# A change to a kernel

A Trainium2 kernel in raw Bass. Each change is traced through the code before it is run; then its result is given, and at the end why.

## The inputs

From the reference program:

~~~python
D_MODEL = 1024
BATCH = 1
SEQ = 2048
DEPTH = 1
DEC_BATCH = 1
DEC_SEQ = 64
PAST_LEN = 1024
CHUNK = 64
D_CONV = 1024
CONV_W = 31
N_HEADS = 16
N_KV_HEADS = 4
HEAD_DIM = 64
GROUP = N_HEADS // N_KV_HEADS
D_ATTN = N_HEADS * HEAD_DIM
IDX_HEADS = 8
IDX_DIM = 64
TOPK_MAX = 256
N_BUCKETS = 32
MAX_DIST = 128
Q_BLOCK = 128
EPS = 1e-6
SPLITS = (2 * D_CONV, D_CONV, D_ATTN, N_KV_HEADS * HEAD_DIM, N_KV_HEADS * HEAD_DIM, D_ATTN,
          IDX_HEADS * IDX_DIM, IDX_DIM, IDX_HEADS, 2 * D_MODEL)
D_IN = 2 * D_CONV + D_CONV + 2 * D_ATTN + 2 * N_KV_HEADS * HEAD_DIM + IDX_HEADS * IDX_DIM + IDX_DIM + IDX_HEADS + 2 * D_MODEL
kernel_name = 'hybrid_conformer_dsa_stream_step'
_drawn_inputs = setup_inputs
def setup_inputs(seed: int = 0) -> dict:
    key = jax.random.key(seed)
    ks = jax.random.split(key, 22)
    def n(k, shape, s):
        return jax.random.normal(k, shape, jnp.float32) * s
    return {
        'x_prompt': n(ks[0], (BATCH, SEQ, D_MODEL), 1.0),
        'x_sample': n(ks[1], (DEC_BATCH, DEC_SEQ, D_MODEL), 1.0),
        'c_prompt': n(ks[2], (BATCH, D_MODEL), 1.0),
        'c_sample': n(ks[3], (DEC_BATCH, D_MODEL), 1.0),
        'cache_k': n(ks[4], (DEPTH, DEC_BATCH, PAST_LEN, N_KV_HEADS, HEAD_DIM), 1.0),
        'cache_v': n(ks[5], (DEPTH, DEC_BATCH, PAST_LEN, N_KV_HEADS, HEAD_DIM), 1.0),
        'cache_kidx': n(ks[6], (DEPTH, DEC_BATCH, PAST_LEN, IDX_DIM), 1.0),
        'state_conv': n(ks[7], (DEPTH, DEC_BATCH, CONV_W - 1, D_CONV), 0.5),
        'rel_bias': n(ks[8], (N_BUCKETS, N_HEADS), 0.5),
        'ada_w': n(ks[9], (DEPTH, D_MODEL, 3 * D_MODEL), D_MODEL ** -0.5),
        'ada_b': n(ks[10], (DEPTH, 3 * D_MODEL), 0.02),
        'norm_pre': 1.0 + n(ks[11], (DEPTH, D_MODEL), 0.05),
        'norm_post': 1.0 + n(ks[12], (DEPTH, D_MODEL), 0.05),
        'w_in': n(ks[13], (DEPTH, D_MODEL, D_IN), D_MODEL ** -0.5),
        'conv_w': n(ks[14], (DEPTH, CONV_W, D_CONV), CONV_W ** -0.5),
        'conv_b': n(ks[15], (DEPTH, D_CONV), 0.02),
        'conv_ln_g': 1.0 + n(ks[16], (DEPTH, D_CONV), 0.05),
        'conv_ln_b': n(ks[17], (DEPTH, D_CONV), 0.02),
        'w_conv_out': n(ks[18], (DEPTH, D_CONV, D_MODEL), D_CONV ** -0.5),
        'w_attn_out': n(ks[19], (DEPTH, D_ATTN, D_MODEL), D_ATTN ** -0.5),
        'w_out': n(ks[20], (DEPTH, D_MODEL, D_MODEL), D_MODEL ** -0.5),
    }
def setup_inputs(seed=0):
    import zlib
    import numpy as np
    out = dict(_drawn_inputs(seed))
    spreads = {}
    factors = {'conv_b': 3.937, 'conv_ln_b': 5.993}
    for name, (base, spread) in spreads.items():
        noise = np.random.default_rng([zlib.crc32(name.encode()), seed]).standard_normal(out[name].shape)
        drawn = base * np.exp(spread * noise) if base else spread * noise
        out[name] = __import__('jax').numpy.asarray(drawn.astype(out[name].dtype))
    for name, factor in factors.items():
        out[name] = (out[name] * factor).astype(out[name].dtype)
    return out
~~~

## The kernel

This version passes the check below. Parts that the changes do not touch are left out, as marked.

~~~python
import math
from contextlib import ExitStack
import numpy as np
import concourse.bass as bass
from concourse import mybir
F32 = mybir.dt.float32
F32R = mybir.dt.float32r
BF16 = mybir.dt.bfloat16
F16 = mybir.dt.float16
I32 = mybir.dt.int32
ALU = mybir.AluOpType
ACT = mybir.ActivationFunctionType
AX = mybir.AxisListType
ds = bass.ds
P = 128
D = 1024
KC = D // P
SEQ, DEC, PAST = 2048, 64, 1024
T = SEQ + DEC
NT = SEQ // P
CHUNK = 64
CONV_W = 31
STATE = CONV_W - 1
# ... lines 24 to 29 left out
KEYS = SEQ + PAST + DEC
# ... lines 31 to 39 left out
ROWW = 2 * KV * HD + HD + IH
# ... lines 41 to 46 left out
MASKPAD = 64
KPAD = KEYS + MASKPAD
W = T // 2
R_CONV, R_GPRE, R_GPOST, R_LNG, R_LNB, R_CONVB, R_ADAB, R_C, R_STATE = 0, 31, 32, 33, 34, 35, 36, 39, 41
# ... lines 51 to 72 left out
class Memory:
    def __init__(self, nc, ctx):
        self.nc, self.ctx = nc, ctx
        sb = lambda n, s, d=F32: ctx.enter_context(nc.sbuf_tensor(n, s, d))
        self.ident = sb("ident", [P, P])
# ... lines 78 to 80 left out
        self.vecs = sb("vecs", [P, KC, NROWS])
        self.mod = sb("mod", [P, 3, KC, 2])
        self.mod_a = sb("mod_a", [P, KC, 2])
        self.gate_g = sb("gate_g", [P, KC, 2])
        self.rstd = sb("rstd", [P, NT + 1])
        self.wi = sb("wi", [P, NT + 1, IH])
        self.psum = [ctx.enter_context(nc.psum_tensor(f"psum{i}", [P, 2048], F32)) for i in range(2)]
# ... lines 88 to 97 stand in the diff
        held = []
        def clear():
            self.nc.clear_and_free_semaphores(held)
            self.nc.all_engine_barrier()
        def sem(name):
            held.append(self.nc.alloc_semaphore(name=prefix + name))
            return held[-1]
        ctx.callback(clear)
        return sem
    def high(self, parts):
        return (self.end - sum((int(np.prod(shape[1:])) * mybir.dt.size(dt) + 63) // 64 * 64 for shape, dt in parts)) // 64 * 64
    def layout(self, name, parts, at=None):
        at, out = self.base if at is None else at, []
        self.at = {}
# ... lines 112 to 123 left out
def front_stage(nc, mem, x, w, out, scr):
    with ExitStack() as ctx:
        sem = mem.signals(ctx, "front_")
        parts = mem.layout("fr", [([P, NT + 1, D], F32), ([P, KC, ROWW], F32R), ([P, KC, ROWW], F32R)]
# ... lines 128 to 157 left out
        NTL = NT + 1
# ... lines 159 to 167 left out
        s_ident, s_vt, s_vecs, s_silu, s_zero = (sem(n) for n in ("ident", "vt", "vecs", "silu", "zero"))
# ... lines 169 to 172 left out
        s_xn, s_t, s_h, s_hi, s_lo, s_mm, s_stage, s_kt, s_kte = (sem(n) for n in
# ... lines 174 to 185 left out
        modt, ct = mem.bank(7)[:, 448:480], mem.bank(7)[:, 480:496]
# ... lines 187 to 272 left out
        def _(act):
# ... lines 274 to 298 left out
            def high(t):
                act.wait_ge(s_h, t + 1)
                if t == KEEP:
                    act.wait_ge(mem.s_bias, 16)
                if t >= KEEP + 2:
                    act.wait_ge(s_mm, t - 1)
                    act.wait_ge(s_hid[t % 2], 32 * ((t - KEEP) // 2))
                if t == KEEP + 2:
                    act.wait_ge(s_tail, 32)
                nc.scalar.copy(parts_of(t)[0], h[t % 2][:]).then_inc(s_hi, 1)
# ... lines 309 to 438 left out
        def _(pe):
            def modulation(c):
                pe.wait_ge(s_ada[c], 16)
                for j in range(4):
                    ins = nc.tensor.matmul(mem.bank(2 + j)[0:2, :], silu_c[:, c, :], ada[c][:, j * 512:(j + 1) * 512],
# ... lines 444 to 528 left out
def idle_products(nc, to, of, n):
    for _ in range(n):
        nc.tensor.matmul(to[:, 0:P], of[:], of[:], start=True, stop=True)
# ... lines 532 to 551 left out
        self.s_hi, self.s_split, self.s_mm, self.s_read = sem("hi"), sem("split"), sem("mm"), sem("read")
# ... lines 553 to 564 left out
    def product_by_thirds(self, pe, b, before, ahi, alo, ready=None, done=None):
# ... lines 566 to 579 left out
    def product(self, pe, b, before, ahi, alo, ready=None):
# ... lines 581 to 592 left out
    def __init__(self, engine, sem, done=0):
        self.engine, self.sem, self.done = engine, sem, done
# ... lines 595 to 617 left out
def select_keys(nc, dve, search, s_chain, s_cand, s_sign, scores, masks, cells, junk, equal, rank):
# ... lines 619 to 657 left out
    plain, low, next_low, high, carry = (limbs[:, k, :] for k in range(5))
# ... lines 659 to 693 left out
def gate_stage(nc, mem, w, scr, kept, early):
    total = score_offset(NT) + SKEYS
    search = Search()
    with ExitStack() as ctx:
        sem = mem.signals(ctx, "gate_")
        ntk = NT - 1
        parts = mem.layout("gt", [([P, total], F32)] + [([P, W], F32)] * 4 + [([P, KC, P], F32)] * 2 + [([P, KC, P], F32R)] * 4)
        scores, stage, raw, whi, wlo = parts[0], parts[1:5], parts[5:7], parts[7:9], parts[9:11]
        raw_at = [mem.at["gt5"], mem.at["gt6"]]
        QB = 4
        KIW = (4 * KEYS + 63) // 64 * 64
        at = mem.at["gt10"] + 4 * KC * P
        ki, *rest = mem.layout("gs", [([P, KEYS], F32R)] + [([P, QB, P], F32R)] * 4, at=at)
        qhi, qlo = rest[0:2], rest[2:4]
        ki_raw = nc.alloc_sbuf_tensor_at("gs_raw", [P, KEYS], F32, offset=at + KIW)
        assert at + 2 * KIW <= mem.high([([P, KC, W], F32R)] * 2)
# ... lines 710 to 719 stand in the diff
        junks = (junk2, rank)
        ahi, alo = kept
        early_hi, early_lo, early_raw = early
        second = mem.layout("gb", [([P, KC, W], F32R)] * 2)
        qi_hi = [nc.alloc_sbuf_tensor_at(f"gq_hi{b}", [P, W], F32R, offset=mem.base + (4 * total + 63) // 64 * 64 + 4 * W * b) for b in range(2)]
        qi_lo = [nc.alloc_sbuf_tensor_at(f"gq_lo{b}", [P, W], F32R, offset=mem.base + (4 * total + 63) // 64 * 64 + 4 * W * (2 + b)) for b in range(2)]
        relu = stage[2:4]
        UW, YH = STATE + SEQ + STATE + DEC - W, SEQ + STATE + DEC - W
        (masks, *conv) = mem.layout("cv", [([P, total + MASKPAD], BF16)] + [([P, UW], F32)] * 4 + [([P, YH], F32)] * 4)
# ... lines 729 to 731 left out
        pr = Products(nc, sem, raw, whi, wlo, psum, mem.ones)
# ... lines 733 to 735 left out
        spare = [nc.alloc_sbuf_tensor_at(f"gt_spare{b}", [P, KC, P], F32R, offset=raw_at[b]) for b in range(2)]
# ... lines 737 to 743 left out
        s_dot, s_relu, s_acc = sem("dot"), sem("relu"), sem("acc")
        s_chunk, s_wst, s_wld = sem("chunk"), [sem("wst0"), sem("wst1")], [sem("wld0"), sem("wld1")]
# ... lines 746 to 752 stand in the diff
        kinds = {"u": (C_A, ACT.Sigmoid, 1.0, None), "gm": (C_GM, ACT.Sigmoid, 1.0, "gm"),
                 "gc": (C_GC, ACT.Silu, 1.0, "gc"), "ga": (C_GA, ACT.Silu, 1.0, "ga"),
                 "q": (C_Q, ACT.Copy, HD ** -0.5, "q")}
        QI, FRONT, E = 8, 6, 2
# ... lines 757 to 760 left out
        BLOCKS = 2 * half_pairs
# ... lines 762 to 764 left out
        TAPS = 2 * (CONV_W + 1)
# ... lines 766 to 776 left out
        PER = 9 * KC
# ... lines 778 to 800 left out
        def _(sp):
# ... lines 802 to 827 left out
            def queries(k):
# ... lines 829 to 836 left out
                for part, name in ((qhi, "qih"), (qlo, "qil")):
                    for half in range(2):
                        sp.dma_start(part[k % 2][half * HD:(half + 1) * HD, :, 0:n].bitcast(F32),
                                     scr[name].rearrange("(h d) t -> d h t", d=HD)[:, QB * g:QB * (g + 1), t * P:t * P + n]).then_inc(s_q[k % 2], 16)
            for n in range(QI):
                store(n)
                if n + 3 >= E + 4:
                    load(n + 3)
                if n == 3:
# ... lines 846 to 859 stand in the diff
            sp.wait_ge(mem.s_bias, 16)
            for k, name in enumerate(("bias", "biasT")):
                to = scr[name][:, 0:P * BROW].rearrange("h (q r) -> h q r", q=P)
                sp.dma_start(to, scr["rows"][:, k * BROW:(k + 1) * BROW].unsqueeze(1).to_broadcast([HEADS, P, BROW])).then_inc(mem.s_bias, 16)
# ... lines 864 to 895 left out
        def _(pool):
# ... lines 897 to 900 left out
            def gated(m):
# ... lines 902 to 906 left out
                nc.gpsimd.tensor_tensor(ustage[:], stage[e][:], stage[e + 1][:], ALU.mult).then_inc(s_u, 1)
                store(m)
            def cast(j, b):
# ... lines 910 to 913 left out
                nc.gpsimd.tensor_tensor(whi[b][:], of[:], pr.ones, ALU.mult).then_inc(pr.s_hi, 1)
                pool.wait_ge(pr.s_hi, 2 * j + b + 1)
# ... lines 916 to 930 left out
        def _(pe):
# ... lines 932 to 935 left out
            def chunk(of, wt, c, hi, lo):
                for k in range(3):
                    for j in range(3):
                        ins = product(of, wt, c, k, j, hi, lo)
                return ins
            for n in range(QI):
# ... lines 942 to 948 left out
                for c in range(KC):
                    ins = chunk(psum[n % 2], wt, c, *(second if n >= QI // 2 else kept))
                ins.then_inc(s_early if n < E else pr.s_mm, 1)
            def beside(i):
                n, c, k, j = QI + i // PER, i % PER // 9, i % 9 // 3, i % 3
                if i % PER == 0:
                    pe.wait_ge(pr.s_split, n - E + 1)
                    pe.wait_ge(pr.s_read, n)
# ... lines 957 to 974 stand in the diff
                    for o, w_ in pieces_of(t):
                        if count >= 2:
                            pe.wait_ge(s_relu, count - 1)
                        for at, m in widths(0, w_):
                            keys = ki[:, key0 + o + at:key0 + o + at + m]
                            nc.tensor.matmul(dots[count % 2][:, at:at + m], qhi[k % 2][:, h, :], keys, start=True, stop=False)
                            ins = nc.tensor.matmul(dots[count % 2][:, at:at + m], qlo[k % 2][:, h, :], keys, start=False, stop=True)
                        ins.then_inc(s_dot, 1)
# ... lines 983 to 986 left out
            def block_of(m, b, last=False):
# ... lines 988 to 990 left out
                for c in range(KC):
                    ins = chunk(psum[b], (whi[b], wlo[b]), c, ahi, alo)
                    if last and c < KC - 1:
                        ins.then_inc(s_chunk, 1)
                ins.then_inc(pr.s_mm, 1)
            def later_block(m, b, loaded, count):
# ... lines 997 to 999 left out
                for c in range(KC):
                    ins = chunk(psum[b], (whi[1 - b], wlo[1 - b]), c, ahi, alo)
                ins.then_inc(pr.s_mm, 1)
            def first_pair():
                n = QI + BLOCKS
                for c in range(KC):
                    pe.wait_ge(s_act[c], 32)
                    for b in range(2):
# ... lines 1008 to 1010 left out
                        ins = chunk(psum[b], later(BLOCKS + b), c, ahi, alo)
                        if c == KC - 1:
                            ins.then_inc(pr.s_mm, 1)
# ... lines 1014 to 1026 left out
        def _(act):
# ... lines 1028 to 1082 left out
            for t, g in units:
                for h in range(QB):
                    for o, w_ in pieces_of(t):
                        if count < 2:
                            act.wait_ge(s_qst[count], 128)
                        else:
                            act.wait_ge(s_acc, count - 1)
# ... lines 1090 to 1119 left out
        def _(dve):
# ... lines 1121 to 1129 left out
            for t, g in units:
                pieces = pieces_of(t)
                for h in range(QB):
                    for o, w_ in pieces:
# ... lines 1134 to 1136 left out
                        if g == 0 and h == 0:
                            ins = nc.vector.tensor_scalar(out, relu[count % 2][:, 0:w_], wh, None, ALU.mult)
                        else:
                            dve.wait_ge(s_acc, count - len(pieces) + 1)
                            ins = nc.vector.scalar_tensor_tensor(out, relu[count % 2][:, 0:w_], wh, out, ALU.mult, ALU.add)
                        ins.then_inc(s_acc, 1)
                        count += 1
                if t < NT and g == IH // QB - 1:
# ... lines 1145 to 1156 stand in the diff
            last.then_inc(s_clear, 1)
            def gated(m):
                e = 2 * (pairs[m][2] % 2)
                dve.wait_ge(pr.s_read, QI + 2 * (m + 1))
                dve.wait_ge(s_ustore, 16 * u_done[m])
                nc.vector.tensor_tensor(ustage[:], stage[e][:], stage[e + 1][:], ALU.mult).then_inc(s_u, 1)
# ... lines 1163 to 1166 left out
            for k in range(8):
# ... lines 1168 to 1170 left out
                base = TAPS * k
                dve.wait_ge(s_uload[k % 2], 32 * (k // 2 + 1) if half == 0 else 64 + 64 * (k // 2 - 1))
                for c, mine, _ in both:
                    if half:
                        ins = nc.vector.tensor_copy(mine[:, UW - DEC - STATE:UW - DEC], mem.vecs[:, c, R_STATE:R_STATE + STATE])
                    else:
                        ins = nc.vector.memset(mine[:, 0:STATE], 0.0)
                    ins.then_inc(s_tap, 1)
                dve.wait_ge(s_tap, base + 2)
                if k >= 2:
                    dve.wait_ge(s_ystore[k % 2], 32 * (k // 2))
                for k_ in range(CONV_W):
                    for e, (c, mine, to) in enumerate(both):
                        tap = mem.vecs[:, c, R_CONV + k_:R_CONV + k_ + 1]
                        if k_ == 0:
                            ins = nc.vector.tensor_scalar(to[:, 0:width], mine[:, 0:width], tap, mem.vecs[:, c, R_CONVB:R_CONVB + 1],
                                                          ALU.mult, ALU.add)
                        else:
                            dve.wait_ge(s_tap, base + 2 * k_ + e + 1)
                            ins = nc.vector.scalar_tensor_tensor(to[:, 0:width], mine[:, k_:k_ + width], tap, to[:, 0:width], ALU.mult, ALU.add)
                        ins.then_inc(s_tap, 1)
# ... lines 1192 to 1194 left out
                dve.wait_ge(s_tap, base + TAPS)
    return masks
class AttentionPlan:
    LAG = 2
    MOST = 4
    RING = 3
# ... lines 1201 to 1208 left out
        self.last = self.first[1:] + [len(self.pairs)]
        self.last = [n - 1 for n in self.last]
# ... lines 1211 to 1235 left out
        at = lambda when: {s: [u for u, w in enumerate(when) if w == s] for s in self.steps}
# ... lines 1237 to 1264 left out
    def chunks(self, u):
        width = keys_of(self.units[u][1])[1]
        last = self.near(u)[0]
# ... lines 1268 to 1270 left out
        out = [(k, min(size, rest - k)) for k in range(0, rest, size)]
        assert len(out) == n
# ... lines 1273 to 1279 stand in the diff
    NTL = NT + 1
    VB = (SEQ + PAST) // P + 1
# ... lines 1282 to 1284 left out
    with ExitStack() as ctx:
        sem = lambda n: ctx.enter_context(nc.semaphore("att_" + n))
        parts = mem.layout("at", [([P, total + MASKPAD], BF16)]
# ... lines 1288 to 1297 left out
                           + [([VW, Q4], F32)] * 2 + [([P, GW], F32)] * 2
                           + [([P, 2, P], F32)] * 5
# ... lines 1300 to 1306 stand in the diff
        near, junk = parts[28:30], parts[30:32]
        accs, orow = parts[32:34], parts[34:36]
        ga, astage = parts[36:39], parts[39:41]
        zs, ident4, ident_r = parts[41:43], parts[43], parts[44]
        mx, rinv = parts[45:47]
        plo = [nc.alloc_sbuf_tensor_at(f"at_plo{i}", [P, 2, 512], F32R, offset=mem.at[f"at{22 + i}"]) for i in range(3)]
        ktmp = nc.alloc_sbuf_tensor_at("at_ktmp", [P, KPAD // 2], F32R, offset=mem.at["at7"])
        st = [mem.psum[0][:, k * 1024:(k + 1) * 1024].rearrange("p (b n) -> p b n", b=2) for k in range(2)]
        acc, ring = mem.bank(4), [mem.bank(5 + k) for k in range(plan.RING)]
        s_v, s_k, s_b = sem("v"), sem("k"), sem("b")
        s_q, s_ga, s_st = [sem("q0"), sem("q1")], [sem(f"ga{i}") for i in range(3)], [sem("st0"), sem("st1")]
        s_set, s_vst, s_ktmp, s_kst, s_bias, s_query, s_near = (sem(n) for n in ("set", "vst", "ktmp", "kst", "bias", "query", "near"))
        s_rp, s_ring, s_S, s_phi, s_plo, s_pv = (sem(n) for n in ("rp", "ring", "S", "phi", "plo", "pv"))
        s_neg, s_zp, s_aux, s_acc, s_ri, s_gate = (sem(n) for n in ("neg", "zp", "aux", "acc", "ri", "gate"))
        POOL_SET, DVE_SET = 4, 4
# ... lines 1322 to 1327 stand in the diff
            return ring[plan.turn[key] % plan.RING]
        def buffer_free(engine, u):
# ... lines 1330 to 1332 left out
        def _(sp):
            def group(g):
# ... lines 1335 to 1342 left out
                if g == 0:
                    sp.dma_start(kst[0][0:HD, 0:FRONT].bitcast(F32), scr["k"][0:HD, 0:FRONT]).then_inc(s_front, 16)
                    sp.dma_start(kst[0][low, 0:FRONT].bitcast(F32), scr["k"][0:HD, 0:FRONT]).then_inc(s_front, 16)
# ... lines 1346 to 1349 left out
                for half in range(2):
                    cut = slice(0 if g else FRONT, KEYS)
                    sp.dma_start(kst[g % 2][half * HD:(half + 1) * HD, cut].bitcast(F32), scr["k"][g * HD:(g + 1) * HD, cut]).then_inc(s_k, 16)
                if g == 0:
                    bias_columns(0)
                sp.dma_start(vraw[:, 0:NT, :], out["v_prompt"].rearrange("(i p) d -> p i d", p=P)[:, :, cols]).then_inc(s_v, 16)
                sp.dma_start(vraw[:, NT:VB - 1, :], x["cache_v"][0, 0].rearrange("(i p) g d -> p i (g d)", p=P)[:, :, cols]).then_inc(s_v, 16)
                sp.dma_start(vraw[0:DEC, VB - 1, :], out["v_sample"][:, cols]).then_inc(s_v, 16)
# ... lines 1358 to 1384 left out
            def store(u):
                g, t = units[u]
                n = plan.queries(u)
# ... lines 1388 to 1393 stand in the diff
                for u in plan.queries_at[s]:
                    if u:
# ... lines 1396 to 1401 stand in the diff
                sp.wait_ge(s_st[b], 16 * (len(units) // 2))
        @block.gpsimd
        def _(pool):
            nc.gpsimd.memset(vraw[DEC:P, VB - 1, :], 0.0).then_inc(s_vst, 1)
            pool.wait_ge(s_vst, 1)
            for b in range(2):
                nc.gpsimd.memset(zs[b][:].bitcast(F32), 0.0).then_inc(s_set, 1)
                nc.gpsimd.memset(vst[b][:].rearrange("p v s d -> p (v s) d")[:, :, HD:VW].bitcast(F32), 0.0).then_inc(s_set, 1)
            def so_far(g, k):
                pool.wait_ge(s_near, GROUP * (NTL * (g - 1) + k) + 2)
            def values_high(g, k):
                b = g % 2
                so_far(g, k)
                nc.gpsimd.memset(vraw[DEC:P, VB - 1, :], 0.0).then_inc(s_vst, 1)
                pool.wait_ge(s_vst, 3 * g + 1)
                pool.wait_ge(s_v, 48 * (g + 1))
                if g >= 2:
                    pool.wait_ge(s_pv, plan.last[NTL * (g - 1) - 1] + 1)
                nc.gpsimd.tensor_copy(vst[b][:, :, 0, 0:HD], vraw[:]).then_inc(s_vst, 1)
# ... lines 1421 to 1423 left out
            def values_low(g, k=None):
# ... lines 1425 to 1428 left out
                nc.gpsimd.tensor_tensor(vst[b][:, :, 1, 0:HD], vraw[:], vst[b][:, :, 0, 0:HD].bitcast(F32), ALU.subtract).then_inc(s_vst, 1)
                pool.wait_ge(s_vst, 3 * g + 3)
            def keys_high(g, k, c):
# ... lines 1432 to 1435 left out
                if g == 1 and c == 0:
                    nc.gpsimd.memset(k2[1][HD:VW, :].bitcast(F32), 1.0).then_inc(s_set, 1)
# ... lines 1438 to 1440 left out
                nc.gpsimd.tensor_copy(ktmp[low, :], kst[b][low, cols].bitcast(F32)).then_inc(s_ktmp, 1)
                pool.wait_ge(s_ktmp, 4 * g + 2 * c + 1)
            def keys_low(g, k, c):
# ... lines 1444 to 1446 left out
                nc.gpsimd.tensor_tensor(kst[b][low, cols], kst[b][low, cols].bitcast(F32), ktmp[low, :].bitcast(F32), ALU.subtract).then_inc(s_ktmp, 1)
                pool.wait_ge(s_ktmp, 4 * g + 2 * c + 2)
            def group_high(g, k):
# ... lines 1450 to 1452 left out
                nc.gpsimd.tensor_copy(kst[b][0:HD, :], kst[b][0:HD, :].bitcast(F32)).then_inc(s_kst, 1)
# ... lines 1454 to 1500 left out
        def _(pe):
# ... lines 1502 to 1531 left out
            def values(j, k):
# ... lines 1533 to 1537 left out
                if k == 0:
                    pe.wait_ge(s_plo, j + 1)
                    if b == 0:
                        if u >= 1:
                            pe.wait_ge(s_acc, u)
# ... lines 1543 to 1554 left out
                elif former is not None:
                    pe.wait_ge(s_ring, plan.slot[former] + 1)
            def largest(u, h, c):
# ... lines 1558 to 1570 stand in the diff
                        pe.wait_ge(s_ktmp, 4 * g + 4)
                ring_free(("max", u, h, c))
                at = h * plan.queries(u)
                nc.tensor.matmul(bank(("max", u, h, c))[:, 0:w], qhi[u % 3][:, at:at + P], kst[g % 2][:, key0:key0 + w],
# ... lines 1575 to 1582 left out
            def rows(u):
                n = plan.queries(u)
                pe.wait_ge(s_acc, u + 1)
# ... lines 1586 to 1617 left out
        def _(act):
            nc.scalar.preload_act_table(ACT.Exp)
            act.wait_ge(s_front, 32)
            nc.scalar.copy(kst[0][0:HD, 0:FRONT], kst[0][0:HD, 0:FRONT].bitcast(F32)).then_inc(s_fhi, 1)
            act.wait_ge(s_k, 32)
            nc.scalar.copy(kst[0][0:HD, FRONT:KEYS], kst[0][0:HD, FRONT:KEYS].bitcast(F32)).then_inc(s_kst, 1)
# ... lines 1624 to 1626 left out
            nc.scalar.copy(k2[0][0:HD, :], kst[0][0:HD, :].bitcast(F32)).then_inc(s_k2, 1)
# ... lines 1628 to 1631 left out
            nc.scalar.copy(vst[0][:, :, 0, 0:HD], vraw[:]).then_inc(s_vst, 1)
# ... lines 1633 to 1657 left out
        def _(dve):
# ... lines 1659 to 1665 left out
            for c in range(2):
# ... lines 1667 to 1674 left out
                nc.vector.tensor_tensor(kst[0][low, cols], kst[0][low, cols].bitcast(F32), ktmp0[low, cols].bitcast(F32), ALU.subtract).then_inc(s_ktmp, 1)
            dve.wait_ge(s_set, POOL_SET + DVE_SET)
            def largest(u, h, c):
# ... lines 1678 to 1692 left out
                nc.vector.tensor_tensor_reduce(out=junk[r % 2][:, 0:w], in0=bank(("max", u, h, c))[:, 0:w], in1=other, scale=1.0, scalar=LOWEST,
                                               op0=ALU.add, op1=ALU.max, accum_out=mx[:, u % 2, h, c:c + 1]).then_inc(s_ring, 1)
# ... lines 1695 to 1700 left out
            def rows(u):
# ... lines 1702 to 1711 left out
                nc.vector.tensor_tensor(orow[u % 2][0:n, :].rearrange("p (h d) -> p h d", h=GROUP), src[:, :, 0:HD],
                                        rinv[0:n, u % 2, :].unsqueeze(2).to_broadcast([n, GROUP, HD]), ALU.mult).then_inc(s_ring, 1)
            def columns(u):
# ... lines 1715 to 1719 left out
                nc.vector.tensor_tensor(astage[u % 2][:, :, 0:n], bank(("cols", u))[:, 0:2 * n].rearrange("p (c q) -> p c q", c=2),
                                        ga[u % 3][:, :, 0:n], ALU.mult).then_inc(s_gate, 1)
                dve.wait_ge(s_gate, u + 1)
                nc.vector.memset(rinv[:, u % 2, :], 1.0).then_inc(s_ring, 1)
            for s in plan.steps:
# ... lines 1725 to 1734 left out
                                            phi[j % 3][:, 0:len(mine), 0:n].bitcast(F32), ALU.subtract).then_inc(s_plo, 1)
                for u in plan.rows_at[s]:
                    rows(u)
                for u in plan.cols_at[s]:
                    columns(u)
def branch_stage(nc, mem, x, w, out, scr):
    runs = [(half, name) for name in ("a", "c") for half in range(2)]
    LAST = len(runs) - 1
    weight, gate_row = {"a": "w_attn_out", "c": "w_conv_out"}, {"c": 0, "a": D}
    CW, NCH = W // 3, 3
    BLOCKS = [(r, k, k % 2) for r in range(len(runs)) for k in range(KC)]
    HALVES = 2 * KC
    with ExitStack() as ctx:
# ... lines 1748 to 1753 stand in the diff
        gain, mhi, mlo, xt = parts[16:20]
        square = [nc.alloc_sbuf_tensor_at(f"br_square{h}", [P, KC, W], F32, offset=mem.at[f"br{2 * h}"]) for h in range(2)]
        y = [nc.alloc_sbuf_tensor_at(f"br_y{h}", [P, KC, W], F32, offset=mem.at[f"br{2 * h + 1}"]) for h in range(2)]
        small = mem.layout("bn", [([P, CW], F32)] * 4 + [([P, KC, 2, STATE], F32), ([STATE, 2, D], F32), ([P, 1], F32)], at=mem.at["br16"])
        inv, tmp = small[0:2], small[2:4]
        tails, states, eps = small[4:7]
        out_hi, out_lo = mem.layout("ow", [([P, KC, D], F32R)] * 2)
        out_raw = nc.alloc_sbuf_tensor_at("ow_raw", [P, KC, D], F32, offset=mem.at["ow1"])
# ... lines 1762 to 1764 left out
        pr = Products(nc, sem, raw, whi, wlo, psum, mem.ones)
# ... lines 1766 to 1771 left out
        s_y, s_gc = [sem(f"y{j}") for j in range(NCH)], [sem(f"gc{j}") for j in range(NCH)]
        s_eps, s_sum, s_mean, s_diff, s_sq, s_sqsum, s_var, s_root, s_step, s_unit, s_silu, s_out, s_nhi, s_nlo = (
# ... lines 1774 to 1779 stand in the diff
            half, j = r - 1, slot
            return NCH * half + j if 0 <= half < 2 and 0 <= j < NCH else None
# ... lines 1782 to 1786 left out
        def _(sp):
            def load_y(half):
                of = scr["y"].rearrange("(c p) t -> p c t", p=P)
                for j in range(NCH):
                    if j + 1 < NCH:
                        sp.wait_ge(s_third, 2 * half + j + 1)
# ... lines 1793 to 1811 left out
        def _(act):
# ... lines 1813 to 1856 left out
            def high(q):
                half, at = q // NCH, cols(q)
                act.wait_ge(s_out, q + 1)
                nc.scalar.copy(acts[half][0][:, :, at], y[half][:, :, at]).then_inc(s_nhi, 1)
# ... lines 1861 to 1891 left out
        def _(pool):
# ... lines 1893 to 1906 left out
            def add_squares(q):
                sq, at = square[q // NCH], cols(q)
                pool.wait_ge(s_sq, q + 1)
                for i, m in enumerate((4, 2, 1)):
                    if i:
                        pool.wait_ge(s_sqsum, 3 * q + i)
                    nc.gpsimd.tensor_tensor(sq[:, 0:m, at], sq[:, 0:m, at], sq[:, m:2 * m, at], ALU.add).then_inc(s_sqsum, 1)
# ... lines 1914 to 1927 left out
            for b in range(2):
                pool.wait_ge(s_store[b], 16 * (len(BLOCKS) // 2 - 1))
# ... lines 1930 to 1935 stand in the diff
                for c in range(4):
                    last = nc.tensor.matmul(gains[k][:, c * P:(c + 1) * P],
                                            mem.gate_g[:, first + c, stream:stream + 1].to_broadcast([P, P]),
                                            mem.ident[:], start=True, stop=True)
# ... lines 1940 to 1945 stand in the diff
                    last = nc.tensor.transpose(turned[c // 4][:, (c % 4) * P:(c % 4 + 1) * P], tails[:, c, k, :], mem.ident[:])
                last.then_inc(s_tt, 1)
# ... lines 1948 to 1956 left out
            def variance(q):
                pe.wait_ge(s_sqsum, 3 * (q + 1))
                if q % NCH == 1:
                    pe.wait_ge(s_diff, q + 2)
# ... lines 1961 to 1969 stand in the diff
                        pe.wait_ge(s_acts, 2 * KC)
                if r >= 2 and k == 0:
                    pr.product_by_thirds(pe, b, n // 2, *acts[r % 2], ready=(s_nlo, NCH * (r - 2)))
                elif r < 2 and k == KC - 1:
                    pr.product_by_thirds(pe, b, n // 2, *acts[r % 2], done=s_third)
                else:
                    pr.product(pe, b, n // 2, *acts[r % 2], ready=s_flo if n == 0 else None)
# ... lines 1977 to 1987 left out
        def _(dve):
# ... lines 1989 to 2000 left out
            def add_up(q):
# ... lines 2002 to 2004 left out
                nc.vector.tensor_tensor(to[:, 0:4, at], of[:, 0:4, at], of[:, 4:8, at], ALU.add).then_inc(s_sum, 1)
                dve.wait_ge(s_sum, 3 * q + 1)
                nc.vector.tensor_tensor(to[:, 0:2, at], to[:, 0:2, at], to[:, 2:4, at], ALU.add).then_inc(s_sum, 1)
                dve.wait_ge(s_sum, 3 * q + 2)
                nc.vector.tensor_tensor(to[:, 0, at], to[:, 0, at], to[:, 1, at], ALU.add).then_inc(s_sum, 1)
# ... lines 2010 to 2013 left out
            def scale(q):
                mine, i, t = y[q // NCH][:, :, cols(q)], inv[q % 2][:], tmp[q % 2][:]
                dve.wait_ge(s_root, 2 * q + 2)
                nc.vector.tensor_tensor(t, i, i, ALU.mult).then_inc(s_step, 1)
                dve.wait_ge(s_step, 4 * q + 1)
                nc.vector.scalar_tensor_tensor(t, var(q), EPS, t, ALU.add, ALU.mult).then_inc(s_step, 1)
                dve.wait_ge(s_step, 4 * q + 2)
                nc.vector.tensor_scalar(t, t, -0.5, 1.5, ALU.mult, ALU.add).then_inc(s_step, 1)
                dve.wait_ge(s_step, 4 * q + 3)
                nc.vector.tensor_tensor(i, i, t, ALU.mult).then_inc(s_step, 1)
                dve.wait_ge(s_step, 4 * q + 4)
                dve.wait_ge(s_sq, q + 1)
                nc.vector.tensor_tensor(mine, mine, wide(i), ALU.mult).then_inc(s_unit, 1)
            def gated(q):
# ... lines 2028 to 2030 left out
                nc.vector.tensor_tensor(mine, mine, square[q // NCH][:, :, at], ALU.mult).then_inc(s_out, 1)
# ... lines 2032 to 2035 left out
            def evict(n):
# ... lines 2037 to 2041 left out
                nc.vector.tensor_tensor(thirds(stage[b], W // 3), psum[b][:, :, 0:W // 3], thirds(gate[b], W // 3), ALU.mult).then_inc(pr.s_read, 1)
                if runs[r][1] == "c":
                    m = n - HALVES
                    dve.wait_ge(s_old[b], 16 * (m // 2 + 1))
                    dve.wait_ge(pr.s_read, n + 1)
                    nc.vector.tensor_tensor(stage[b][:], stage[b][:], old[b][:], ALU.add).then_inc(s_merged, 1)
            for c in range(KC):
# ... lines 2049 to 2054 stand in the diff
                if n in (2, 4):
                    which = n // 2 - 1
                    dve.wait_ge(s_tt, which + 1)
# ... lines 2058 to 2074 left out
def output_stage(nc, mem, x, out, scr, ready):
    with ExitStack() as ctx:
        sem = lambda n: ctx.enter_context(nc.semaphore("out_" + n))
        whi, wlo, gain, mhi0, mlo0, xt0 = ready
        parts = mem.layout("ou", [([P, KC, P], F32R)] * 2 + [([P, D], F32)] * 3 + [([P, 2], F32)] * 4, at=mem.base + 2 * KC * W * 4)
# ... lines 2080 to 2084 left out
        s_hi, s_lo, s_mm, s_ss, s_dve, s_sqrt, s_y = (sem(n) for n in ("hi", "lo", "mm", "ss", "dve", "sqrt", "y"))
        PER = 7
# ... lines 2087 to 2121 left out
        def _(act):
            nc.scalar.preload_act_table(ACT.Sqrt)
            def high(t, b, before):
                act.wait_ge(s_m[b], 16 * (before + b))
                nc.scalar.copy(mhi[b][:], mlo[b][:].bitcast(F32)).then_inc(s_hi, 1)
# ... lines 2127 to 2135 left out
        def _(dve):
            def low(t, b, before):
                dve.wait_ge(s_hi, t)
                nc.vector.tensor_tensor(mlo[b][:], mlo[b][:].bitcast(F32), mhi[b][:].bitcast(F32), ALU.subtract).then_inc(s_lo, 1)
            def finish(t, b, before):
                col = slice(b, b + 1)
                v, r, w_ = ms[:, col], inv[:, col], newton[:, col]
                base = PER * t
                dve.wait_ge(s_ss, t + 1)
                nc.vector.tensor_scalar(v, ssq[:, col], 1.0 / D, EPS, ALU.mult, ALU.add).then_inc(s_dve, 1)
                dve.wait_ge(s_sqrt, t + 1)
                nc.vector.reciprocal(r, r).then_inc(s_dve, 1)
                dve.wait_ge(s_dve, base + 2)
                nc.vector.tensor_tensor(w_, r, r, ALU.mult).then_inc(s_dve, 1)
                dve.wait_ge(s_dve, base + 3)
                nc.vector.tensor_tensor(w_, w_, v, ALU.mult).then_inc(s_dve, 1)
                dve.wait_ge(s_dve, base + 4)
                nc.vector.tensor_scalar(w_, w_, -0.5, 1.5, ALU.mult, ALU.add).then_inc(s_dve, 1)
                dve.wait_ge(s_dve, base + 5)
                nc.vector.tensor_tensor(r, r, w_, ALU.mult).then_inc(s_dve, 1)
                if is_later(before):
                    dve.wait_ge(s_store[b], 16 * before)
                dve.wait_ge(s_dve, base + 6)
                nc.vector.scalar_tensor_tensor(yt[b][:], psum[b], r, gain[:, 1 if sample(t) else 0, :], ALU.mult, ALU.mult).then_inc(s_dve, 1)
                if b or is_later(before):
                    dve.wait_ge(s_x[b], 16 * (before + b))
                dve.wait_ge(s_dve, base + 7)
                nc.vector.tensor_tensor(yt[b][:], yt[b][:], xt[b][:], ALU.add).then_inc(s_y, 1)
# ... lines 2164 to 2187 left out
def build(nc, x, w, out, scr, upto=99, probe=None):
    with ExitStack() as ctx:
        mem = Memory(nc, ctx)
        kept, early = front_stage(nc, mem, x, w, out, scr)
        if upto >= 4:
            masks = gate_stage(nc, mem, w, scr, kept, early)
# ... lines 2194 to 2200 stand in the diff
            output_stage(nc, mem, x, out, scr, ready)
SCRATCH = {"k": (KV * HD, KEYS), "ki": (HD, KEYS), "bias": (HEADS, P * BROW), "biasT": (HEADS, P * BROW + NEAR), "hhi": (P, KC, T), "hlo": (P, KC, T),
           "qih": (IH * HD, T), "qil": (IH * HD, T), "q": (D, T), "u": (D, T), "y": (D, YW), "gm": (2 * D, T), "gc": (D, T), "ga": (D, T),
           "a": (D, T), "m": (D, T), "m2": (D, T), "ws": (56, 2, P, KC * P), "rows": (HEADS, 2 * BROW)}
INPUTS = ["x_prompt", "x_sample", "c_prompt", "c_sample", "cache_k", "cache_v", "cache_kidx", "state_conv", "rel_bias",
          "ada_w", "ada_b", "norm_pre", "norm_post", "w_in", "conv_w", "conv_b", "conv_ln_g", "conv_ln_b",
          "w_conv_out", "w_attn_out", "w_out"]
OUTPUTS = [("y_prompt", (1, SEQ, D), (SEQ, D)), ("y_sample", (1, DEC, D), (DEC, D)),
           ("k_prompt", (1, 1, SEQ, KV, HD), (SEQ, KV * HD)), ("v_prompt", (1, 1, SEQ, KV, HD), (SEQ, KV * HD)),
           ("ki_prompt", (1, 1, SEQ, HD), (SEQ, HD)), ("conv_prompt", (1, 1, STATE, D), (STATE, D)),
# ... lines 2211 to 2228 left out
~~~

## The check

Each version is built for the chip and then run in the instruction-level simulator with its race detector on. The run must end, and the outputs must be finite and agree with the reference within bounds. A version can fail by a data race, a semaphore race, a deadlock, NaN or inf, wrong values, a read of memory that it has not written, or a refusal by the build. The simulator fills memory that was never written with NaN and refuses most reads of bytes that still belong to an earlier tile.

## Change 1, to the kernel above

~~~diff
--- before.py
+++ after.py
@@ -88,10 +88,13 @@
         self.s_bias = nc.alloc_semaphore(name="bias_rows")
         self.s_cache = nc.alloc_semaphore(name="cache_rows")
         self.s_last = nc.alloc_semaphore(name="last_merged")
+        self.s_third = nc.alloc_semaphore(name="gate_third")
         self.base = (nc.sbuf_base + 63) // 64 * 64
         size = nc.sbuf_usable_end - self.base - 64
         ctx.enter_context(nc.sbuf_tensor("arena", [P, size // 4 - 16], F32))
         self.end = self.base + size - 64
+    def gate_third_at(self):
+        return self.base + 2 * ((4 * KC * W + 63) // 64 * 64)
     def bank(self, n):
         return self.psum[n // 4][:, (n % 4) * 512:(n % 4 + 1) * 512]
     def signals(self, ctx, prefix):
@@ -710,10 +713,6 @@
         late = mem.layout("gl", [([P, W], F32)] + [([P, SEQ], BF16)] * 3 + [([P, SEQ], F16)]
                           + [([P, ntk], F32)] * 3 + [([P, ntk], I32)] * 4 + [([P, 1], I32), ([P, 5, ntk], I32)], at=at)
         ustage, junk, equal, junk2, rank = late[0:5]
-        GATED = KC
-        gate_at = at + KIW + 16 * QB * P
-        gate_w = nc.alloc_sbuf_tensor_at("gate_w", [P, KC, P], F32, offset=gate_at)
-        assert gate_at + 4 * KC * P <= mem.high([([P, KC, W], F32R)] * 2)
         cells = {"count": late[5], "goal": late[6], "short": late[7], "value": late[8],
                  "candidate": late[9], "taken": late[10], "flip": late[11], "bit": late[12], "limbs": late[13]}
         assert mem.at["gl13"] + 20 * ntk <= mem.high([([P, KC, W], F32R)] * 2)
@@ -746,7 +745,6 @@
         s_store = [sem("store0"), sem("store1")]
         s_u, s_ustore, s_chain, s_clear, s_tap = sem("u"), sem("ustore"), sem("chain"), sem("clear"), sem("tap")
         s_cand, s_sign = sem("cand"), sem("sign")
-        s_gload, s_gmm, s_gmod = sem("gload"), sem("gmm"), sem("gmod")
         s_uload = [sem("uload0"), sem("uload1")]
         s_ystore = [sem("ystore0"), sem("ystore1")]
         w_in = w["w_in"][0].rearrange("(c p) n -> p c n", p=P)
@@ -846,14 +844,8 @@
                     queries(0)
                     queries(1)
             loaded = QI + 3
-            def gate_weights(f):
-                if f:
-                    sp.wait_ge(s_gmm, f)
-                sp.dma_start(gate_w[:], w["ada_w"][0].rearrange("(c p) n -> p c n", p=P)[:, :, 2 * D + f * P:2 * D + (f + 1) * P]).then_inc(s_gload, 16)
             for k in range(2, len(units)):
                 queries(k)
-                if k % 2 == 0 and k // 2 - 1 < GATED:
-                    gate_weights(k // 2 - 1)
                 while PER * (loaded - QI - 2) <= fill_after[dots_after[k - 1] - 1]:
                     load(loaded)
                     loaded += 1
@@ -957,18 +949,11 @@
                 ins = product(psum[1], (whi[n % 2], wlo[n % 2]), c, k, j, ahi, alo)
                 if i % PER == PER - 1:
                     ins.then_inc(pr.s_mm, 1)
-            def gate_columns(f):
-                pe.wait_ge(s_gload, 16 * (f + 1))
-                for c in range(KC):
-                    ins = nc.tensor.matmul(mem.bank(7)[:, 2 * f:2 * f + 2], gate_w[:, c, :], mem.mod[:, 2, c, :], start=(c == 0), stop=(c == KC - 1))
-                ins.then_inc(s_gmm, 1)
             pe.wait_ge(s_kis, 2)
             pe.wait_ge(pr.s_read, QI - 1)
             idle_products(nc, mem.bank(0), mem.ident, 36)
             count = done = 0
             for k, (t, g) in enumerate(units):
-                if k % 2 == 1 and 0 <= k // 2 - 1 < GATED:
-                    gate_columns(k // 2 - 1)
                 key0, width = keys_of(t)
                 pe.wait_ge(s_q[k % 2], 64 * (k // 2 + 1))
                 for h in range(QB):
@@ -1145,12 +1130,6 @@
                     width = keys_of(t)[1]
                     dve.wait_ge(s_acc, count)
                     nc.vector.memset(part_of(scores, t)[0:CHUNK, width - CHUNK:width], LOWEST)
-            dve.wait_ge(s_gmm, GATED)
-            nc.vector.tensor_tensor(mem.mod[:, 2], mem.bank(7)[:, 0:2 * KC].rearrange("p (c s) -> p c s", c=KC),
-                                    mem.vecs[:, :, R_ADAB + 2:R_ADAB + 3].to_broadcast([P, KC, 2]), ALU.add).then_inc(s_gmod, 1)
-            dve.wait_ge(s_gmod, 1)
-            nc.vector.tensor_tensor(mem.gate_g[:], mem.mod[:, 2],
-                                    mem.vecs[:, :, R_GPOST:R_GPOST + 1].to_broadcast([P, KC, 2]), ALU.mult).then_inc(s_gmod, 1)
             select_keys(nc, dve, search, s_chain, s_cand, s_sign, scores, masks, cells, junk, equal, rank)
             for b in range(4):
                 last = nc.vector.memset(u[b][:, 0:STATE], 0.0)
@@ -1273,7 +1252,7 @@
         return out + [(rest, last)]
     def pair(self, s):
         return s if 0 <= s < len(self.pairs) else None
-def attention_stage(nc, mem, x, out, scr, masks):
+def attention_stage(nc, mem, x, w, out, scr, masks):
     total = score_offset(NT) + SKEYS
     plan = AttentionPlan()
     units, pairs = plan.units, plan.pairs
@@ -1300,7 +1279,7 @@
                            + [([P, GROUP, VW], F32R)] * 2
                            + [([P, Q4], BF16), ([P, P], F32R)]
                            + [([P, 2, GROUP, 4], F32), ([P, 2, GROUP], F32)])
-        masks_, kst, k2, vst, vraw = parts[0], parts[1:3], parts[3:5], parts[5:7], parts[7]
+        masks_, kst, k2, vst, vraw = parts[0], [parts[3], parts[1]], [parts[4], parts[2]], parts[5:7], parts[7]
         bias, bth, btl = parts[8:10], parts[10:12], parts[12:14]
         qraw, qhi, q2 = parts[14:16], parts[16:19], parts[19:22]
         prob, phi = parts[22:25], parts[25:28]
@@ -1322,6 +1301,8 @@
         low = slice(HD, P)
         s_k2, s_pad, s_front, s_brow, s_fhi = (sem(n) for n in ("k2", "pad", "front", "brow", "fhi"))
         FRONT = KPAD // 2
+        gate_w = nc.alloc_sbuf_tensor_at("at_gate_w", [P, KC, D], F32, offset=mem.gate_third_at())
+        assert mem.at["at3"] <= mem.gate_third_at() and mem.gate_third_at() + 4 * KC * D <= mem.at["at6"]
         ktmp0 = nc.alloc_sbuf_tensor_at("at_ktmp0", [P, KPAD], F32R, offset=mem.at["at22"])
         block = ctx.enter_context(nc.Block())
         def bank(key):
@@ -1388,6 +1369,9 @@
                 sp.wait_ge(s_gate, u + 1)
                 sp.dma_start(scr["a"][g * GW:(g + 1) * GW, t * P:t * P + n].rearrange("(c p) t -> p c t", p=P),
                              astage[u % 2][:, :, 0:n]).then_inc(s_st[u % 2], 16)
+            def gate_third():
+                sp.wait_ge(s_acc, 3 * NTL)
+                sp.dma_start(gate_w[:], w["ada_w"][0].rearrange("(c p) n -> p c n", p=P)[:, :, 2 * D:3 * D]).then_inc(mem.s_third, 16)
             for s in plan.steps:
                 if s in plan.group_at:
                     group(plan.group_at[s])
@@ -1396,6 +1380,8 @@
                         queries(u)
                 for u in plan.store_at[s]:
                     store(u)
+                    if u == 3 * NTL + 2:
+                        gate_third()
                 for u in plan.gates_at[s]:
                     gates(u)
             for b in range(2):
@@ -1558,13 +1544,10 @@
                 g, t = units[u]
                 k, w = plan.chunks(u)[c]
                 key0 = keys_of(t)[0] + k
-                if h == 0 and c == 0 and u < 2:
-                    idle_products(nc, acc, mem.ident, 20)
                 if h == 0 and c == 0:
                     pe.wait_ge(s_query, 2 * u + 2)
                     if u == 0:
                         pe.wait_ge(s_fhi, 1)
-                        idle_products(nc, acc, mem.ident, 12)
                         pe.wait_ge(s_ktmp, 2)
                     if u == 1 or u and u % NTL == 0:
                         pe.wait_ge(s_kst, g + 1)
@@ -1748,6 +1731,8 @@
         sem = lambda n: ctx.enter_context(nc.semaphore("br_" + n))
         parts = mem.layout("br", [([P, KC, W], F32R)] * 4 + [([P, KC, P], F32)] * 2 + [([P, KC, P], F32R)] * 4
                            + [([P, W], F32)] * 6 + [([P, 2, D], F32)] + [([P, KC, P], F32R)] * 2 + [([P, D], F32)])
+        gate_w = nc.alloc_sbuf_tensor_at("br_gate_w", [P, KC, D], F32, offset=mem.gate_third_at())
+        assert mem.at["br2"] == mem.gate_third_at() and mem.gate_third_at() + 4 * KC * D <= mem.at["br3"]
         acts = [parts[0:2], parts[2:4]]
         raw, whi, wlo = parts[4:6], parts[6:8], parts[8:10]
         gate, old, stage = parts[10:12], parts[12:14], parts[14:16]
@@ -1774,6 +1759,8 @@
             sem(n) for n in ("eps", "sum", "mean", "diff", "sq", "sqsum", "var", "root", "step", "unit", "silu", "out", "nhi", "nlo"))
         s_tail, s_tt, s_st, s_sst = sem("tail"), sem("tt"), sem("st"), sem("sst")
         s_third = sem("third")
+        s_gmm, s_gmod = sem("gmm"), sem("gmod")
+        modt = mem.bank(7)[:, 0:2 * KC]
         gains = [mem.psum[k % 2][:, 1536:2048] for k in range(4)]
         block = ctx.enter_context(nc.Block())
         def normed(r, slot):
@@ -1930,6 +1917,7 @@
         @block.tensor
         def _(pe):
             def spread(k):
+                pe.wait_ge(s_gmod, 2)
                 if k >= 2:
                     pe.wait_ge(s_gain, k - 1)
                 stream, first = k // 2, 4 * (k % 2)
@@ -1940,6 +1928,7 @@
                 last.then_inc(s_bc, 1)
             def turn(k):
                 pe.wait_ge(s_tail, 32)
+                pe.wait_ge(s_gmod, 1)
                 if k:
                     pe.wait_ge(s_st, 2 * k)
                 for c in range(KC):
@@ -1961,9 +1950,11 @@
                 elif q:
                     pe.wait_ge(s_unit, q if q % NCH == 0 else q - 1)
                 nc.tensor.matmul(var(q), mem.mean_ones[:], square[q // NCH][:, 0, cols(q)], start=True, stop=True).then_inc(s_var, 1)
-            idle_products(nc, mem.bank(7), mem.ident, 24)
-            pe.wait_ge(pr.s_hi, 1)
-            idle_products(nc, mem.bank(7), mem.ident, 8)
+            pe.wait_ge(mem.s_third, 16)
+            for f in range(KC):
+                for c in range(KC):
+                    last = nc.tensor.matmul(modt[:, 2 * f:2 * f + 2], gate_w[:, c, f * P:(f + 1) * P], mem.mod[:, 2, c, :], start=(c == 0), stop=(c == KC - 1))
+            last.then_inc(s_gmm, 1)
             for n, (r, k, b) in enumerate(BLOCKS):
                 if k == 0:
                     if r == 1:
@@ -2049,6 +2040,12 @@
                 dve.wait_ge(s_fhi, c + 1)
                 nc.vector.tensor_tensor(acts[0][1][:, c, :], acts[0][1][:, c, :].bitcast(F32), acts[0][0][:, c, :].bitcast(F32),
                                         ALU.subtract).then_inc(s_flo, 1)
+            dve.wait_ge(s_gmm, 1)
+            nc.vector.tensor_tensor(mem.mod[:, 2], modt.rearrange("p (c s) -> p c s", c=KC),
+                                    mem.vecs[:, :, R_ADAB + 2:R_ADAB + 3].to_broadcast([P, KC, 2]), ALU.add).then_inc(s_gmod, 1)
+            dve.wait_ge(s_gmod, 1)
+            nc.vector.tensor_tensor(mem.gate_g[:], mem.mod[:, 2],
+                                    mem.vecs[:, :, R_GPOST:R_GPOST + 1].to_broadcast([P, KC, 2]), ALU.mult).then_inc(s_gmod, 1)
             for n, (r, k, b) in enumerate(BLOCKS):
                 if r == 0:
                     split(k)
@@ -2194,7 +2191,7 @@
             if probe and upto == 4:
                 probe(nc, masks)
         if upto >= 6:
-            attention_stage(nc, mem, x, out, scr, masks)
+            attention_stage(nc, mem, x, w, out, scr, masks)
         if upto >= 7:
             ready = branch_stage(nc, mem, x, w, out, scr)
         if upto >= 8:
~~~

### Trace

1. Hunks in order.
   - Memory: adds semaphore `s_third` and address `gate_third_at()`.
   - Gate stage: drops `gate_w`, `GATED`, the semaphores `s_gload, s_gmm, s_gmod`, the SP loads, the PE `gate_columns` into bank 7, and the two DVE gate operations before `select_keys`.
   - Attention: gains parameter `w`, and reorders `kst` and `k2` over parts 1 to 4. It overlays `at_gate_w` on at3..at6, issues one DMA after `store(3*NTL+2)`, and drops the idle products into bank 4.
   - Branch: overlays `br_gate_w` on br2, adds `s_gmm, s_gmod` and `modt` in bank 7, and adds waits in `spread` and `turn`. 64 matmuls replace the idle products, and two DVE operations come before the block loop.
   - build: passes `w`.

2. Address. W = 1056, so 4·KC·W = 33792 = 528·64. `gate_third_at()` is base + 67584. The weights take 4·8·1024 = 32768 bytes, ending at base + 100352. In the branch stage the first two parts end at 67584, so `mem.at["br2"] == mem.gate_third_at()` holds, and br3 is at 101376 ≥ 100352. Both names give the same shape and address, so the bytes written as `at_gate_w` are those read as `br_gate_w`.

3. Do the attention asserts hold? The definition of `score_offset` is left out. With causal widths of 128(t+1), total is 17408 + 1088 = 18496, so the masks take 2·18560 = 37120 bytes. Two key tensors of 3200·4 = 12800 bytes put at3 at 62720 ≤ 67584. at5 is then 88320. `vst` has VB = 25 and 2·VW words per block, 200·VW bytes; with VW = 65 that is 13000, padded to 13056, so at6 is 101376 ≥ 100352. The sum fits on these assumed values.

4. Are the swapped parts interchangeable? The shape list for parts 1 to 4 is left out. `nc.scalar.copy(k2[0][0:HD, :], kst[0][0:HD, :]...)` shows equal widths in the free dimension. If `k2` had only VW partitions, `kst[0][low, ...]` would run outside part 3. The printed lines do not settle the partition count. `kst[0]`, `k2[0]` and `vst[0]` now lie in at3, at4 and at5, exactly the overlaid range.

5. Does the DMA overwrite live data? NTL = 17 and groups use `b = g % 2`. Group 2 covers units 34 to 50 and is the last on buffer 0; group 3 uses `kst[1]`, `k2[1]` and `vst[1]`, in parts 1, 2 and 6. `sp.wait_ge(s_acc, 3 * NTL)` waits for 51. `rows(u)` takes `s_acc, u + 1` as accumulator u being out, so 51 means unit 50 was evacuated after its value products. Its key products feed those value products. Pool's in-place splits for group 2 precede them through `s_kst`, `s_ktmp` and `s_vst`. The memset `k2[1][HD:VW, :]` happens only at g == 1. No printed line touches buffer 0 in group 3.

6. Can that wait hang? `store(53)` has already waited for `s_gate` 54, by which time the accumulator of unit 53 is out. The wait is met at once, and unit 53 exists among 68 units.

7. Does parameter `w` collide? `k, w = plan.chunks(u)[c]` is local to `largest` and does not hide it from `gate_third`. The printed part of `_(sp)` binds no `w` of its own.

8. The DMA crosses a stage end without a wait by SP. Its semaphore belongs to Memory and is neither cleared nor freed in attention. Its only increment is 16, and PE waits for 16 before reading. The Trainium skill's DMA page says that the full 16 means all data landed; this is what PE waits for.

9. Who writes br2 first in the branch stage, and is it after the DMA and the PE reads? br2 is `acts[1][0]` and `square[1]`. For run 0, raw data arrives in `acts[0][1]` and the high part is copied to `acts[0][0]`; by the same form run 1 loads into br3, outside the overlay. The high part of run 1 is made in `split(k)`, whose body is left out. PE waits `s_acts, 2 * KC`, two increments per chunk, which matches high and low both made by DVE there. DVE calls `split(k)` inside the block loop, after `dve.wait_ge(s_gmm, 1)`. That increment sits on the last of 64 in-order matmuls, themselves after `s_third`. On that reading the first write is ordered. An ACT-made high part would instead race; this is the main open point. `square[1]` is used much later, in the normalization.

10. Bank 7 in the branch. `modt` is columns 0:16 of bank 7. Each f group runs start to stop before the next, so clearing bits with the next start loses nothing: the PSUM page says bits are cleared, not data. `gains[1]` and `gains[3]` are bank 7 too; `spread` waits `s_gmod` 2, after the DVE read of `modt`. `turn` waits for 1, the increment of the reading instruction itself. The products use 3 banks of each psum tensor (`0:W // 3` per bank), not bank 7. `variance` follows in later runs and so follows `turn`.

11. Cycle? PE waits only `s_third` before the matmuls. DVE waits `s_fhi` 8 times, giving `s_flo`, then `s_gmm`, then `s_gmod` 1 from its own operation. ACT's `s_fhi` served the same DVE loop before the change. PE's first product needs `s_flo`, and `spread` needs `s_gmod` 2; neither depends on a PE product. No cycle shows.

12. Values. Stationary `gate_w[:, c, f*128:(f+1)*128]` against `mem.mod[:, 2, c, :]` is the old product with a whole-row tile, F32 with F32, N = 2, and columns 2D + f·128 as before. `mem.mod[:, 2]` and `mem.vecs` are Memory tensors and survive. `mem.mod[:, 2]` is overwritten only after `s_gmm`. `gate_g` is written under `s_gmod` 2 and read by `spread` after it. The vector add takes one PSUM input, which is legal.

13. What did the removed gate waits protect? `late` overlays `ki` and the query tiles. Its first three kinds of buffer take 4224 + 4·4096 = 20608 bytes, and the cells pass 20736, where the old `gate_w` began, so `s_gmm` guarded those cells. That tensor is gone. For `ki` and the queries, DVE's last accumulations follow ACT's relu and hence PE's dots. These remain ordered.

14. The memset of `scores` has no increment, and the removed `s_gmod` wait used to lie between it and `select_keys`. Is the read still ordered? If the sample tile closes `units`, later operations increment `s_acc` and are waited for (`count - len(pieces) + 1`), covering the memset. If tile 15 closed it, only the first lines of `select_keys` could cover it. The order of `units` and those lines are left out. The condition `t < NT` shows that the sample is in the list, but not its place.

15. Removed idle products wrote banks nobody reads: bank 4 before the value products, bank 7 before the gate. The removed `pe.wait_ge(pr.s_hi, 1)` only timed them; `pr.product` has its own waits on the split weights.

16. Forecast: no certain fault. The riskiest access is the early DMA over buffer 0 and br2. It is closed by `sp.wait_ge(s_acc, 3 * NTL)` on one side and by `dve.wait_ge(s_gmm, 1)` ahead of `split` on the other. What remains is a possible race through an unseen ACT cast or the score memset. A pass is the likelier result.

Verdict before the run: it passes the check (chance of passing: 80 in 100).

### Result

The version read memory that it had not written, or went out of bounds.

~~~text
RuntimeError: Attempt to read data for sbuf tensor br_gate_w_25003 (id: 184) accessed memory that's potentially conflicting with
  - at_gate_w_10512 (line 1304, 
~~~

## Trying a fix

The message refuses a read through `br_gate_w` (id 184) because its bytes may conflict with `at_gate_w`, allocated at line 1304; its second line is cut there. The attention DMA writes 32768 bytes from base + 67584 as `at_gate_w`. The branch stage allocates a second tensor there, `br_gate_w`, which nothing writes, and the 64 matmuls read through it. Step 2 calls equal shape and address enough, but the simulator keeps bytes with the tensor that wrote them; waiting for `s_third` changes no owner. The change set this off with its second allocation in `branch_stage`. A repair has to carry the written handle across the stages. Keeping it on `mem`, which both stages receive, needs no new argument or return value and leaves the prefetch as it is.

~~~diff
--- before.py
+++ after.py
@@ -1302,5 +1302,5 @@
         s_k2, s_pad, s_front, s_brow, s_fhi = (sem(n) for n in ("k2", "pad", "front", "brow", "fhi"))
         FRONT = KPAD // 2
-        gate_w = nc.alloc_sbuf_tensor_at("at_gate_w", [P, KC, D], F32, offset=mem.gate_third_at())
+        gate_w = mem.gate_third = nc.alloc_sbuf_tensor_at("at_gate_w", [P, KC, D], F32, offset=mem.gate_third_at())
         assert mem.at["at3"] <= mem.gate_third_at() and mem.gate_third_at() + 4 * KC * D <= mem.at["at6"]
         ktmp0 = nc.alloc_sbuf_tensor_at("at_ktmp0", [P, KPAD], F32R, offset=mem.at["at22"])
@@ -1732,5 +1732,5 @@
         parts = mem.layout("br", [([P, KC, W], F32R)] * 4 + [([P, KC, P], F32)] * 2 + [([P, KC, P], F32R)] * 4
                            + [([P, W], F32)] * 6 + [([P, 2, D], F32)] + [([P, KC, P], F32R)] * 2 + [([P, D], F32)])
-        gate_w = nc.alloc_sbuf_tensor_at("br_gate_w", [P, KC, D], F32, offset=mem.gate_third_at())
+        gate_w = mem.gate_third
         assert mem.at["br2"] == mem.gate_third_at() and mem.gate_third_at() + 4 * KC * D <= mem.at["br3"]
         acts = [parts[0:2], parts[2:4]]
~~~

The DMA and the 64 matmuls then name one tensor, so the read finds its own bytes, and both address asserts stay. No space, wait or count is added. The refused read may have hidden a later fault: if a left-out ACT copy writes `acts[1][0]` before `s_gmm`, the weights are overwritten or a race is reported. The `s_acts` count of `2 * KC` makes DVE the likely writer, so a pass is the likelier result. Chance of passing: 80 in 100.

The patched version passed the check.

The run confirms that a read through the handle that the DMA wrote is accepted, and that no further fault follows under this check; the patched version was not run on a chip. The patch only quiets the check: address, bytes, waits and matmuls are as before. It gives up nothing of the change, neither the early load nor the overlay, and the printed code shows no second place to mend. The try's "has to carry the written handle" is too strong: a load issued in `branch_stage` through `br_gate_w` would also give that name its own bytes, but it would give up the early load.

## Why change 1 failed

The deciding rule is the check's own: most reads of bytes that still belong to an earlier tile are refused, whatever address and wait the reader uses.

Only the checker is known to object. Both names resolve to one address, and the Trainium skill's DMA page says that the full 16 means all data landed. The failing version was not run on a chip.

The kernel before the change wrote and read its `gate_w` through one handle inside `gate_stage`.

The trace in hindsight. Step 2 went wrong: "so the bytes written as `at_gate_w` are those read as `br_gate_w`". It proved equal addresses and took that as proof of a legal read. The stated check also asks whose bytes they are, and the step did not test that.

The printed code was enough. Data that crosses a stage elsewhere travels as a handle: `kept, early`, `masks`, `ready`.

Step 16 repeated the gap. It ranked the overlay as riskiest but closed it with two ordering lines, which say nothing about ownership.

The possible races left open in steps 9 and 14, an unseen ACT cast and the score memset, are not what the message reports. The patched version keeps those lines and passed, so neither makes the check fail there. The sums in steps 2, 3 and 13 recount correctly on their stated assumptions. Step 4's "exactly the overlaid range" is too strong: on step 3's figures the three parts span 62720 to 101376 from the base, and the weights take only 67584 to 100352 inside them. This does not bear on the failure.

To carry over. When a change carries data through two `alloc_sbuf_tensor_at` names at one address, across stages or within one, check that the bytes being read were last written through the name that reads them. Equal offsets and a correct semaphore do not satisfy this simulator, so look for one handle passed along.
